# A change to a kernel

A Trainium2 kernel in raw Bass. Each change is traced through the code before it is run; then its result is given, and at the end why.

## The inputs

From the reference program:

~~~python
D_MODEL = 2048
BATCH = 1
SEQ = 256
DEPTH = 1
DEC_BATCH = 8
DEC_SEQ = 1
PAST_LEN = 1024
PAGE_SIZE = 128
N_ATTN_HEADS = 16
HEAD_DIM = 64
ATTN_WIDTH = N_ATTN_HEADS * HEAD_DIM
MOBA_BLOCK = 256
MOBA_TOPK = 3
Q_SWEEP = 16
D_INNER = D_MODEL
SSM_HEADDIM = 64
N_SSM_HEADS = D_INNER // SSM_HEADDIM
N_SSM_GROUPS = 8
D_STATE = 128
CONV_WIDTH = 4
CONV_DIM = D_INNER + 2 * N_SSM_GROUPS * D_STATE
SSD_CHUNK = 128
D_FF = -(-8 * D_MODEL // (3 * 256)) * 256
EPS = 1e-6
IN_PROJ_DIM = 3 * ATTN_WIDTH + D_INNER + CONV_DIM + N_SSM_HEADS + 2 * D_MODEL
kernel_name = "moba_mamba2_gated_parallel_decoder_step"
_drawn_inputs = setup_inputs
def setup_inputs(seed: int = 0) -> dict:
    key = jax.random.key(seed)
    ks = jax.random.split(key, 28)
    f32 = jnp.float32
    n_pages = PAST_LEN // PAGE_SIZE
    n_used = DEC_BATCH * n_pages
    n_phys = n_used + (n_used + 3) // 4
    def nrm(k, shape, scale=1.0):
        return scale * jax.random.normal(k, shape, f32)
    def gain(k, n):
        return 1.0 + 0.05 * jax.random.normal(k, (DEPTH, n), f32)
    page_table = jax.random.permutation(ks[6], n_phys)[:n_used].reshape(DEC_BATCH, n_pages).astype(jnp.int32)
    dt0 = jnp.exp(jax.random.uniform(ks[11], (DEPTH, N_SSM_HEADS), f32, math.log(1e-3), math.log(1e-1)))
    dt_bias = dt0 + jnp.log(-jnp.expm1(-dt0))
    a_log = jnp.log(jax.random.uniform(ks[12], (DEPTH, N_SSM_HEADS), f32, 1.0, 16.0))
    return {
        "x_prompt": nrm(ks[0], (BATCH, SEQ, D_MODEL)),
        "x_sample": nrm(ks[1], (DEC_BATCH, DEC_SEQ, D_MODEL)),
        "cache_k": nrm(ks[2], (DEPTH, n_phys, PAGE_SIZE, N_ATTN_HEADS, HEAD_DIM)),
        "cache_v": nrm(ks[3], (DEPTH, n_phys, PAGE_SIZE, N_ATTN_HEADS, HEAD_DIM)),
        "state_conv": nrm(ks[4], (DEPTH, DEC_BATCH, CONV_WIDTH - 1, CONV_DIM)),
        "state_ssm": nrm(ks[5], (DEPTH, DEC_BATCH, N_SSM_HEADS, SSM_HEADDIM, D_STATE), 0.3),
        "page_table": page_table,
        "norm_mix_pre": gain(ks[7], D_MODEL),
        "w_in": nrm(ks[8], (DEPTH, D_MODEL, IN_PROJ_DIM), D_MODEL ** -0.5),
        "conv_w": nrm(ks[9], (DEPTH, CONV_WIDTH, CONV_DIM), CONV_WIDTH ** -0.5),
        "conv_b": nrm(ks[10], (DEPTH, CONV_DIM), 0.01),
        "dt_bias": dt_bias,
        "a_log": a_log,
        "d_skip": 1.0 + 0.05 * jax.random.normal(ks[13], (DEPTH, N_SSM_HEADS), f32),
        "ssm_norm": gain(ks[14], D_INNER),
        "w_attn_out": nrm(ks[15], (DEPTH, ATTN_WIDTH, D_MODEL), ATTN_WIDTH ** -0.5),
        "w_ssm_out": nrm(ks[16], (DEPTH, D_INNER, D_MODEL), D_INNER ** -0.5),
        "w_out": nrm(ks[17], (DEPTH, D_MODEL, D_MODEL), D_MODEL ** -0.5),
        "norm_mix_post": gain(ks[18], D_MODEL),
        "norm_ffn_pre": gain(ks[19], D_MODEL),
        "w_gate": nrm(ks[20], (DEPTH, D_MODEL, D_FF), D_MODEL ** -0.5),
        "w_up": nrm(ks[21], (DEPTH, D_MODEL, D_FF), D_MODEL ** -0.5),
        "w_down": nrm(ks[22], (DEPTH, D_FF, D_MODEL), D_FF ** -0.5),
        "norm_ffn_post": gain(ks[23], D_MODEL),
    }
def setup_inputs(seed=0):
    import zlib
    import numpy as np
    out = dict(_drawn_inputs(seed))
    spreads = {}
    factors = {'conv_b': 3.569}
    for name, (base, spread) in spreads.items():
        noise = np.random.default_rng([zlib.crc32(name.encode()), seed]).standard_normal(out[name].shape)
        drawn = base * np.exp(spread * noise) if base else spread * noise
        out[name] = __import__('jax').numpy.asarray(drawn.astype(out[name].dtype))
    for name, factor in factors.items():
        out[name] = (out[name] * factor).astype(out[name].dtype)
    return out
~~~

## The kernel

This version passes the check below. Parts that the changes do not touch are left out, as marked.

~~~python
import concourse.bass as bass
from concourse import mybir
from contextlib import ExitStack
fp32 = mybir.dt.float32
f32r = mybir.dt.float32r
i32 = mybir.dt.int32
ALU = mybir.AluOpType
ACT = mybir.ActivationFunctionType
AX = mybir.AxisListType
P = 128
D = 2048
KT = D // P
TP = 256
NB = 8
T = TP + NB
HEADS = 16
HD = 64
AW = HEADS * HD
AT = AW // P
# ... lines 20 to 26 left out
PAST = 1024
PG = 128
NPG = PAST // PG
# ... lines 30 to 40 left out
def bass_hybrid_decoder_layer(nc, a, o):
    ctx = ExitStack()
    with ctx:
        def sem(name):
            return ctx.enter_context(nc.semaphore(name))
        base = (nc.sbuf_base + 63) // 64 * 64
# ... lines 47 to 58 left out
        ones = keep("ones", [P, P])
# ... lines 60 to 62 left out
        hmask = keep("hmask", [P, 8])
# ... lines 64 to 90 left out
        attn = at("attn", [P, AT, T], fp32, A0)
# ... lines 92 to 112 left out
        sc_flat = at("sc_flat", [P, (NPG + 1) * P + HEADS], fp32, S0)
        sc = sc_flat[:, 0:(NPG + 1) * P].rearrange("p (g b h) -> p g b h", b=NB, h=HEADS)
# ... lines 115 to 138 left out
        own_t = at("own_t", [P, NB * AT], fp32, J1 + 5376)
# ... lines 140 to 192 left out
        part = att_st[:, :, :].rearrange("p a b -> p (a b)")
# ... lines 194 to 198 left out
        side = [ctx.enter_context(nc.psum_tensor(f"side{n}", [P, 512], fp32)) for n in range(4)]
# ... lines 200 to 291 left out
        VE = [[155, 160, 166, 171], [177, 182, 187, 192], [198, 204, 209, 214], [220, 225, 229, 233]]
# ... lines 293 to 295 left out
        K_AT = [30 + int(K_PACE * m) for m in range(NB * NPG)]
        V_AT = [x for four in VE for x in four]
        names = (
# ... lines 299 to 303 left out
            "bc_turned bc_out bp_done bd_cp s2_dec s2_sum st_sum st_mul z_tanh u_done qb_in k_mul k_red sm_pe max_dve "
            "p_sub p_exp p_sum p_done v_mm vm_done vs_mm v_cp smp_cp own_done us_done un_sq un_add un_mm un_sd un_mul u_hi u_lo "
            "a_hi_done a_lo_done ao_sum ao_hi ao_lo sq_done tk_acc tk_sum tk_tr ts_dve ts_pe ts_act tk_turned tk_put tk_back tk_sd m_x1 x1_back x1_out x1_in r2_sd "
            "r2_diag r2_mm ff_tanh ff_prod ff_hi ff_lo yo_done y_out dve_self act_self gp_self").split()
        (hi_done, lo_done, mm_done, rows_in, vecs_in, state_in, cs_out, consts_made, cst_t, rows_cp,
# ... lines 309 to 313 left out
         u_done, qb_in, k_mul, k_red, sm_pe, max_dve, p_sub, p_exp, p_sum, p_done, v_mm, vm_done,
         vs_mm, v_cp, smp_cp, own_done, us_done, un_sq, un_add, un_mm, un_sd, un_mul, u_hi, u_lo, a_hi_done, a_lo_done, ao_sum, ao_hi, ao_lo, sq_done, tk_acc, tk_sum,
         tk_tr, ts_dve, ts_pe, ts_act, tk_turned, tk_put, tk_back, tk_sd, m_x1, x1_back, x1_out, x1_in, r2_sd, r2_diag, r2_mm, ff_tanh, ff_prod, ff_hi,
         ff_lo, yo_done, y_out, dve_self, act_self, gp_self) = [sem(n) for n in names]
        free_out = [sem(f"free_out{n}") for n in range(2)]
        gs_out = [sem(f"gs_out{n}") for n in range(2)]
        ct_out = sem("ct_out")
        loaded = [sem(f"loaded{s}") for s in range(LOADS)]
        x_in = [sem(f"x_in{c}") for c in range(3)]
        kv_in = [sem(f"kv_in{s}") for s in range(4)]
# ... lines 324 to 330 stand in the diff
            if v > 0:
                eng.wait_ge(s, v)
        def then(eng, ins, s, v):
            ins.then_inc(s, 1)
            eng.wait_ge(s, v)
        def all_freed(eng, kind, i):
            p = at_pair[kind, i]
# ... lines 338 to 349 left out
        def by_head(x):
            return x.rearrange("p (h d) -> p h d", d=HD)
# ... lines 352 to 370 left out
        def value_slot(m, half, e):
            i = (4 * m + 2 * half + e) % 6
            return kv[:, i, :] if i < 4 else more_v[:, i - 4, :]
# ... lines 374 to 389 left out
        def _(sp):
# ... lines 391 to 416 left out
            def page_of(b, g):
                return sp.value_load(pages[0:1, NPG * b + g:NPG * b + g + 1], min_val=0,
                                     max_val=a["cache_k"].shape[1] - 1)
            def conv_state(b):
                if b == 2:
                    sp.wait_ge(gp_self, MASKS + 1)
# ... lines 423 to 426 left out
            def key_loads(b):
                for m in range(NB * NPG):
                    if b != max(K_AT[m] - 6, ROWS[0] + 5):
                        continue
                    n, g = m // NPG, m % NPG
# ... lines 432 to 435 left out
                    if g == 0:
                        wait(sp, k_mul, NPG * (n - 1) + 1)
                        sp.dma_start(qb[:, n % 2, :], q_row[n, :].partition_broadcast(P)).then_inc(qb_in, 16)
                    src = kc[bass.ds(page_of(n, g), 1)].rearrange("g p n -> p (g n)")
                    wait(sp, k_red, m - 3)
                    sp.dma_start(page_slot(m), src).then_inc(kv_in[m % 4], 16)
            def value_loads(b):
                for m in range(16):
                    w, k = m // 4, m % 4
                    for half in range(2):
                        if b != V_AT[m] - (6, 4)[half]:
                            continue
                        if m == 0 and half == 0:
                            sp.wait_ge(k_red, NB * NPG)
                        if m == 1 and half == 0:
# ... lines 451 to 457 stand in the diff
            hs = a["state_ssm"][0].rearrange("b h p n -> b (h p) n")
            ho = o["ssm_sample"][0].rearrange("b h p n -> b (h p) n")
            def state_rows(x, n, r):
                return x[n, r * 512:(r + 1) * 512, :].rearrange("(t p) n -> p t n", p=P)
            def states(b):
                for m in range(4 * NB):
                    r, n = m // NB, m % NB
# ... lines 465 to 514 left out
            def decay_rows(b):
# ... lines 516 to 519 left out
                if b == DT + 23:
                    sp.wait_ge(rows_put, 32)
                    by_half = ex_row.rearrange("(t e) n -> e t n", e=2)
                    for e in range(2):
                        sp.dma_start(scal[e * HD:(e + 1) * HD, :, :], by_half[e].partition_broadcast(HD))\
                            .then_inc(sc_in, 16)
                for g in range(NG):
                    if b == SSD[g]:
                        if g == 0:
                            sp.wait_ge(pv_mm, AT)
# ... lines 530 to 589 left out
            for n in range(LOADS):
                if n == 0:
# ... lines 592 to 594 left out
                    continue
# ... lines 596 to 602 left out
            for n, (j, c) in enumerate(y_order):
                if n == len(y_order) - 2:
                    continue
                cols = slice(j * 512, (j + 1) * 512)
# ... lines 607 to 620 left out
        def _(gp):
# ... lines 622 to 625 left out
            def drained(ins):
                made[1] += 1
                then(gp, ins, gp_self, made[1])
            made_one(gp.memset(ident[:, :], 0.0))
            made_one(gp.affine_select(out=ident[:, :], in_=ident[:, :], compare_op=ALU.not_equal, fill=1.0, base=0,
                                      pattern=[[-1, P]], channel_multiplier=1))
            made_one(gp.memset(eps[:, :], EPS))
            made_one(gp.memset(ones[:, :], 1.0))
# ... lines 634 to 638 left out
            drained(gp.affine_select(out=upper[:, :], in_=ones[:, :], compare_op=ALU.is_ge, fill=0.0, base=0,
                                     pattern=[[1, P]], channel_multiplier=-1))
            drained(gp.memset(cmask[:, :], 0.0))
            drained(gp.affine_select(out=cmask[:, P:TP], in_=cmask[:, P:TP], compare_op=ALU.is_ge, fill=NEGF, base=0,
                                     pattern=[[-1, P]], channel_multiplier=1))
            drained(gp.memset(dmask[:, :], 0.0))
            drained(gp.affine_select(out=dmask[:, :], in_=dmask[:, :], compare_op=ALU.is_equal, fill=NEG, base=0,
                                     pattern=[[-1, 64]], channel_multiplier=1))
            drained(gp.memset(bsel[:, :], 1.0))
            for sign, off in ((1, 0), (-1, 31)):
                drained(gp.affine_select(out=bsel[:, :], in_=bsel[:, :], compare_op=ALU.is_ge, fill=0.0, base=off,
# ... lines 650 to 658 stand in the diff
            gp.wait_ge(vecs_in, 64)
            for h in range(2):
                rows = slice(h * HD, (h + 1) * HD)
                drained(gp.tensor_copy(dskip[rows, :], dsk[rows, h:SH:2]))
            gp.wait_ge(cst_turned, 1)
            gp.wait_ge(rows_cp, 3)
            olds = state_t[:, :, 0:3 * NB].rearrange("p t (b w) -> p t b w", w=3)
            for w in range(3):
                k = conv_k[:, w, :].unsqueeze(2).to_broadcast([P, CT, NB])
                drained(gp.tensor_tensor(out=sp_w[:, w], in0=olds[:, :, :, w], in1=k, op=ALU.mult))
            drained(gp.tensor_tensor(out=sp_w[:, 0], in0=sp_w[:, 0], in1=sp_w[:, 1], op=ALU.add))
            drained(gp.tensor_tensor(out=sp_w[:, 0], in0=sp_w[:, 0], in1=sp_w[:, 2], op=ALU.add))
            bias = conv_bias[:, :].unsqueeze(2).to_broadcast([P, CT, NB])
            then(gp, gp.tensor_tensor(out=spre[:, :, :], in0=sp_w[:, 0], in1=bias, op=ALU.add), spre_done, 1)
            def keys(b):
                for m in range(NB * NPG):
                    if b != K_AT[m]:
                        continue
                    n = m // NPG
                    if m % NPG == 0:
                        gp.wait_ge(qb_in, 16 * (n + 1))
                    gp.wait_ge(kv_in[m % 4], 16 * (m // 4 + 1))
                    for c in range(4):
                        cols = slice(c * 256, (c + 1) * 256)
# ... lines 683 to 688 stand in the diff
                    if d == 5:
                        gp.wait_ge(dt_act, 8)
                        gp.wait_ge(xdt_done, 2 * g + 1)
                        wait(gp, fin_mm, g)
                        wait(gp, y_mm, g)
                        w = dend[:, 0, 4 * g:4 * g + 4].unsqueeze(2).to_broadcast([P, 4, HD])
                        then(gp, gp.tensor_tensor(out=by_head(xw1[:, 0]), in0=by_head(xdt[:, 0]), in1=w, op=ALU.mult),
                             xw_done, 3 * g + 1)
                        w = cdec[:, 4 * g:4 * g + 4].unsqueeze(2).to_broadcast([P, 4, HD])
                        gp.tensor_tensor(out=by_head(xw[:, :]), in0=by_head(xw1[:, 0]), in1=w, op=ALU.mult)\
                            .then_inc(xw_done, 1)
                    if d == 6:
                        gp.wait_ge(xdt_done, 2 * g + 2)
                        w = dend[:, 1, 4 * g:4 * g + 4].unsqueeze(2).to_broadcast([P, 4, HD])
                        gp.tensor_tensor(out=by_head(xw1[:, 1]), in0=by_head(xdt[:, 1]), in1=w, op=ALU.mult)\
                            .then_inc(xw_done, 1)
# ... lines 705 to 710 stand in the diff
                return nc.scalar.activation(out, in_, f, **kw)
            self_count = [0]
            def drained(ins):
                self_count[0] += 1
                then(act, ins, act_self, self_count[0])
            def first_rounding(b):
# ... lines 717 to 720 left out
                elif blk.n == 0 or b == 1:
                    act.wait_ge(loaded[s], 16 * (blk.load // LOADS + 1))
                if b == EARLY[0]:
                    act.wait_ge(a_lo_done, AT)
# ... lines 725 to 815 left out
            def attention(b):
                for i in range(AT):
# ... lines 818 to 837 left out
                    if d == 14:
                        act.wait_ge(pv_mm, i + 1)
                        for n in range(2):
                            func(attn[:, i, n * P:(n + 1) * P], side[2 + n][:, 3 * P:4 * P]).then_inc(attn_cp, 1)
# ... lines 842 to 848 left out
            def ssd(b):
                for g in range(NG):
# ... lines 851 to 860 left out
                    if d in (7, 8):
                        c, own = d - 7, (dec_a[:, :, 0:P], dec_b[:, :, :])[d - 7]
# ... lines 863 to 869 left out
                        func(own, own, ACT.Exp, scale=-1.0).then_inc(e_done, 1)
# ... lines 871 to 892 left out
            def softmax(b):
                if b == SEL + 16:
                    act.wait_ge(p_sub, 1)
                    func(sc[:, :, :, :], sc[:, :, :, :], ACT.Exp, scale=SCALE).then_inc(p_exp, 1)
# ... lines 897 to 916 left out
            def attn_halves(b):
                if b == B_AO - 2:
                    act.wait_ge(v_cp, 4)
                    act.wait_ge(u_lo, KT)
                    for k in range(AT):
                        func(a_hi[:, k, :], attn[:, k, :]).then_inc(a_hi_done, 1)
# ... lines 923 to 931 left out
            def x1_squares(j):
# ... lines 933 to 936 left out
                if j == 0:
                    func(mtok[:, 2, 0:P], x1s, ACT.Square, accum_out=part[:, 8:9]).then_inc(ts_act, 1)
# ... lines 939 to 950 left out
            def evac(pr, i, p):
                par = p % 2
                for n in range(pr.halves):
# ... lines 954 to 965 left out
                    elif pr.kind == "ga":
                        act.wait_ge(k_mul, NB * NPG)
# ... lines 968 to 981 left out
                    elif pr.kind in ("o", "dn"):
                        base = 0 if pr.kind == "o" else KT
                        if i == 7:
                            act.wait_ge(tk_tr, base // 4 + n + 1)
                        if i == 0 and base:
                            act.wait_ge(tk_tr, 4)
                        wait(act, tk_acc, base // KT * 7 + i)
                        if i == 0:
                            wait(act, tk_sum, base // KT)
# ... lines 991 to 1042 left out
        def _(dve):
            v = nc.vector
            self_count = [0]
            def drained(ins):
                self_count[0] += 1
                then(dve, ins, dve_self, self_count[0])
# ... lines 1049 to 1072 left out
            def x_first_lo(k):
                dve.wait_ge(h_hi, k + 1)
                stt(x_lo[:, k, 0:TP], h_bank[0][k % 6][:, 0:TP], gains[:, 0, k:k + 1],
                    x_hi[:, k, 0:TP].bitcast(fp32), ALU.mult, ALU.subtract).then_inc(h_lo, 1)
            def h_lo_of(k, gain, m):
                dve.wait_ge(h_hi, KT * m + k + 1)
                stt(x_lo[:, k, 0:TP], h_bank[m][k % len(h_bank[m])][:, 0:TP], gains[:, gain, k:k + 1],
                    x_hi[:, k, 0:TP].bitcast(fp32), ALU.mult, ALU.subtract).then_inc(h_lo, 1)
# ... lines 1081 to 1091 left out
            for c in range(2):
                dve.wait_ge(x_in[c], 16)
                half = xtok[:, c, 1024:2048]
                drained(stt(junk2[:, c, :], half, 1.0, half, ALU.mult, ALU.mult, accum_out=nsum[:, 1, c:c + 1]))
# ... lines 1096 to 1102 left out
            for n in range(2):
                half = xtok[:, 1, n * 1024:(n + 1) * 1024]
                v.tensor_scalar(half, half, nrs[:, 0, 1:2], None, ALU.mult).then_inc(x_half1, 1)
# ... lines 1106 to 1138 left out
            def token_rows(b):
                for m in range(1, 5):
                    if b == ROWS[m]:
                        half = (m - 1) % 2
                        all_freed(dve, "kv"[m // 3], 2 * half + 1)
                        src, dst, ts = (kT, vT)[m // 3], (k_blocks, v_blocks)[m // 3], slice(4 * half, 4 * half + 4)
                        v.transpose(dst[:, ts, :], src[:, ts, 0:TP]).then_inc(kv_turned, 1)
            def own_scores(b):
                if b == ROWS[2] + 6:
                    dve.wait_ge(row_cp, 2)
                    dve.wait_ge(gp_self, MASKS)
                    own = sc_flat[:, NPG * P:(NPG + 1) * P].rearrange("p (q e) -> p q e", e=2)
                    drained(mul(qk[:, :], srow[:, 0, :], srow[:, 1, :]))
                    drained(v.tensor_reduce(out=own_s[:, :], in_=qk[:, :].rearrange("p (e d) -> p e d", d=HD),
                                            axis=AX.X, op=ALU.add))
                    drained(v.tensor_copy(own, dmask[:, :].unsqueeze(2).to_broadcast([P, 64, 2])))
                    v.tensor_tensor(own[0:64], own[0:64], own_s[:, :].unsqueeze(1).to_broadcast([64, 64, 2]), ALU.add)\
                        .then_inc(own_put, 1)
            def attention(b):
                for i in range(AT):
                    d = b - ATT - 5 * i
                    if d == 4:
                        dve.wait_ge(k_out, KV_OUT)
                        dve.wait_ge(gp_self, MASKS)
# ... lines 1163 to 1226 left out
            def ssd(b):
                for g in range(NG):
                    d = b - SSD[g]
                    if d in (4, 5):
# ... lines 1231 to 1234 left out
                        w = dtok[:, 0, c, 4 * g:4 * g + 4].unsqueeze(2).to_broadcast([P, 4, HD])
                        mul(by_head(xdt[:, c]), by_head(side[2 - c][:, 0:256]), w).then_inc(xdt_done, 1)
                    if d == 10:
                        dve.wait_ge(cb_mm, g + 1)
                        drained(mul(cbm[:, :].rearrange("p (c i) -> p c i", c=2),
                                    side[2][:, :].rearrange("p (c i) -> p c i", c=2)[:, :, 0:P],
                                    upper[:, :].unsqueeze(1).to_broadcast([P, 2, P])))
                        dve.wait_ge(e_done, 2 * g + 2)
                        own, past, late = dec_a[:, :, 0:P], dec_a[:, :, P:TP], dec_b[:, :, :]
                        mul(past, past, side[2][:, P:2 * P].unsqueeze(1).to_broadcast([P, 4, P]))
                        mul(own, own, cbm[:, 0:P].unsqueeze(1).to_broadcast([P, 4, P]))
                        mul(late, late, cbm[:, P:2 * P].unsqueeze(1).to_broadcast([P, 4, P])).then_inc(m_done, 1)
                    if d == Y_AT[g] - SSD[g] + 4:
                        dve.wait_ge(y_mm, g + 1)
                        for t in range(2):
                            x = u[:, 2 * g + t, 0:TP]
                            ins = stt(x, x, dskip[:, 2 * g + t:2 * g + t + 1], side[0][:, t * 256:(t + 1) * 256],
                                      ALU.mult, ALU.add)
                        ins.then_inc(y_done, 1)
            def keys(b):
                for m in range(NB * NPG):
                    if b == K_AT[m] + 2:
                        n, g = m // NPG, m % NPG
                        dve.wait_ge(k_mul, m + 1)
                        v.tensor_reduce(out=sc[:, g, n, :], in_=by_head(page_slot(m)), axis=AX.X, op=ALU.add)\
                            .then_inc(k_red, 1)
            def softmax(b):
                scp = sc[:, :, :, :].rearrange("p g b h -> p g (b h)")
                low, eq, rest = m_w[:, 4, :], m_w[:, 5, :], m_w[:, 6, :]
                every = [P, NPG + 1, P]
# ... lines 1265 to 1270 left out
                if b == SEL + 8:
# ... lines 1272 to 1275 left out
                    drained(v.tensor_scalar(rest, m_w[:, 3, :], -1.0, 1.0, ALU.mult, ALU.add))
# ... lines 1277 to 1280 left out
                if b == SEL + 9:
                    for n in range(NBLK):
                        drop = (rest if n == 0 else m_w[:, n, :]).unsqueeze(1).to_broadcast([P, 2, P])
                        drained(stt(scp[:, 2 * n:2 * n + 2], drop, NEG, scp[:, 2 * n:2 * n + 2], ALU.mult, ALU.add))
                    v.tensor_reduce(out=m_w[:, 5, :], in_=scp.rearrange("p g x -> p x g"), axis=AX.X, op=ALU.max)\
                        .then_inc(max_dve, 1)
                if b == SEL + 12:
                    dve.wait_ge(sm_pe, 3)
                    then(dve, v.tensor_reduce(out=m_w[:, 6, 0:1], in_=side[3][:, 0:P], axis=AX.X, op=ALU.max), max_dve, 4)
                    v.tensor_scalar(m_w[:, 7, :], ident[:, :], m_w[:, 6, 0:1], None, ALU.mult).then_inc(max_dve, 1)
                if b == SEL + 15:
                    dve.wait_ge(sm_pe, 4)
                    v.tensor_tensor(scp, scp, side[3][:, 0:P].unsqueeze(1).to_broadcast(every), ALU.subtract)\
# ... lines 1294 to 1298 left out
                if b == SEL + 20:
                    dve.wait_ge(sm_pe, 5)
                    drained(v.reciprocal(m_w[:, 9, :], side[3][:, 0:P]))
                    drained(mul(scp, scp, m_w[:, 9, :].unsqueeze(1).to_broadcast(every)))
                    own = sc_flat[0:64, NPG * P:(NPG + 1) * P].rearrange("p (q e) -> p e q", e=2)
                    v.tensor_reduce(out=own_p[:, :], in_=own, axis=AX.X, op=ALU.add).then_inc(p_done, 1)
                if b == SEL + 23:
                    dve.wait_ge(sm_pe, 6)
                    dve.wait_ge(smp_cp, 3)
# ... lines 1308 to 1326 stand in the diff
                    if b == STATE[m] + 1:
                        r, n, s = m // NB, m % NB, m % 3
                        dve.wait_ge(st_in[s], 32 * (m // 3 + 1))
                        wait(dve, st_sum, m)
                        c = crows[:, s].unsqueeze(2).to_broadcast([P, 2, 2, P])
                        mul(stx[:, :, :].rearrange("p (g t) n -> p g t n", g=2),
                            st[:, s].rearrange("p (g t) n -> p g t n", g=2), c).then_inc(st_mul, 1)
            def new_states(b):
                for m in range(4 * NB):
                    if b == FS[m] + 1:
                        r, n, s = m // NB, m % NB, m % 2
                        dve.wait_ge(s2_dec, m + 1)
                        for t in range(4):
                            ins = stt(st2[:, s, t, :], brows[:, s, t // 2, :], xdts[:, 4 * r + t, n:n + 1], st2[:, s, t, :],
                                      ALU.mult, ALU.add)
# ... lines 1342 to 1346 left out
            def sample_u(b):
                for r in range(4):
                    if b == max(STATE[NB * r + 7] + 3, evac_at(at_pair["z", 2 * r + 1]) + 1):
                        dve.wait_ge(st_sum, NB * (r + 1))
                        dve.wait_ge(u_done, 4 * r + 4)
                        ts = slice(4 * r, 4 * r + 4)
                        xn = u[:, ts, TP:T]
                        dve.wait_ge(bd_cp, r + 1)
                        ys = ysam[:, ts, :]
                        both = both_t[:, :].rearrange("p (t b) -> p t b", b=NB)
                        by_pair = "p (g t) b -> p g t b"
                        drained(mul(xn, xn, dskip[:, ts].unsqueeze(2).to_broadcast([P, 4, NB])))
                        drained(mul(ys, ys, scal[:, ts, NB:2 * NB]))
                        drained(mul(both.rearrange(by_pair, g=2), xdts[:, ts, :].rearrange(by_pair, g=2),
                                    bcd[:, r].unsqueeze(2).to_broadcast([P, 2, 2, NB])))
                        drained(v.tensor_tensor(ys, ys, both, ALU.add))
                        drained(v.tensor_tensor(xn, xn, ys, ALU.add))
                        drained(mul(xn, xn, zs[:, ts, :]))
                        v.tensor_scalar(xn, xn, 0.5, None, ALU.mult).then_inc(us_done, 1)
# ... lines 1366 to 1369 left out
            def u_norm(b):
# ... lines 1371 to 1373 left out
                for g in range(NG):
# ... lines 1375 to 1378 left out
                    if b == UN[g] + 5:
                        dve.wait_ge(un_sd, g + 1)
                        drained(v.reciprocal(un[:, g % 4, :], un[:, g % 4, :]))
                        for t in (2 * g, 2 * g + 1):
                            stt(u[:, t, :], u[:, t, :], gains[:, 4, t:t + 1], un[:, g % 4, :], ALU.mult, ALU.mult)\
# ... lines 1384 to 1387 left out
            def attn_halves(b):
                if b == B_AO - 2:
                    for k in range(AT):
                        dve.wait_ge(a_hi_done, k + 1)
                        v.tensor_tensor(a_lo[:, k, :], attn[:, k, :], a_hi[:, k, :].bitcast(fp32), ALU.subtract)\
                            .then_inc(a_lo_done, 1)
            def x1_chunk(j, c0=0, c1=512):
                cols = slice(j * 512 + c0, j * 512 + c1)
# ... lines 1396 to 1399 left out
                for c in range(2):
                    m = mtok[:, c, cols] if j < 3 else side[c][:, :]
                    x = x1tok[:, c, cols]
                    stt(x, m, nrs[:, 1, c:c + 1], x, ALU.mult, ALU.add).then_inc(m_x1, 1)
            def sample_columns(i):
                return v.tensor_copy(tmps[:, :, 2 * i:2 * i + 2], tmp[:, :, TP:T].rearrange("p n b -> p b n"))
            def second_norm():
# ... lines 1407 to 1411 left out
                stt(x1s, side[2][:, 0:P], nrs[:, 1, 2:3], x1s, ALU.mult, ALU.add).then_inc(ts_dve, 1)
                x1_chunk(0, P, 512)
                dve.wait_ge(ts_pe, 3)
                mul(hs, side[2][:, 256:384].rearrange("p (b t) -> p t b", t=KT),
                    gains[:, 2, :].unsqueeze(2).to_broadcast([P, KT, NB])).then_inc(ts_dve, 1)
# ... lines 1417 to 1442 left out
            def evac(pr, i, p):
# ... lines 1444 to 1446 left out
                if pr.kind == "z":
                    for n in range(2):
# ... lines 1449 to 1455 left out
                        stt(x, tmp[:, n, 0:TP], 0.5, x, ALU.mult, ALU.mult).then_inc(u_done, 1)
# ... lines 1457 to 1475 left out
                if pr.kind in ("o", "dn") and i < 7:
                    done = (7 if pr.kind == "dn" else 0) + i
                    dve.wait_ge(free_out[par], freed(p))
                    if done == 0:
                        v.tensor_copy(spread.rearrange("p (b t) -> p b t", t=KT),
                                      ident[0:NB, 0:NB].unsqueeze(2).to_broadcast([NB, NB, KT])).then_inc(ts_dve, 1)
# ... lines 1482 to 1553 left out
            for j, c in y_order:
# ... lines 1555 to 1560 left out
                stt(y, f_part(j, c), nrs[:, 3, c:c + 1], y, ALU.mult, ALU.add).then_inc(yo_done, 1)
        @block.tensor
        def _(pe):
            mm = nc.tensor.matmul
# ... lines 1565 to 1569 left out
            def products(b, blk):
# ... lines 1571 to 1585 left out
                if pr.kind == "ao" and fresh:
                    pe.wait_ge(a_lo_done, AT)
# ... lines 1588 to 1607 left out
            def fresh_products(b, blk):
# ... lines 1609 to 1613 left out
                for k in range(KG):
# ... lines 1615 to 1618 left out
                    if x == 10:
                        pe.wait_ge(ts_act, 4)
                        mm(side[2][:, 130:132], same[:, :], part[:, 8:10], start=True, stop=True).then_inc(ts_pe, 1)
# ... lines 1622 to 1670 left out
            def time_steps(b):
# ... lines 1672 to 1677 left out
                if b == DT + 6:
                    pe.wait_ge(dt_dve, 4)
                    pe.wait_ge(gp_self, MASKS)
# ... lines 1681 to 1688 left out
            def attention(b):
                for i in range(AT):
                    d = b - ATT - 5 * i
                    if d == 0:
# ... lines 1693 to 1695 left out
                        heads = [[y[x * HD:(x + 1) * HD, i, :] for y in (attn, kT)] for x in range(2)]
# ... lines 1697 to 1709 left out
                    if d == 10:
                        pe.wait_ge(v_back, 32)
                        pe.wait_ge(pt_cp, 2 * i + 2)
                        heads = [(slice(x * HD, (x + 1) * HD), slice(i * P + x * HD, i * P + (x + 1) * HD))
# ... lines 1714 to 1720 left out
            def ssd(b):
                for g in range(NG):
                    d = b - SSD[g]
                    j = g // 2
                    if b == Y_AT[g]:
                        wait(pe, y_done, g)
                        pe.wait_ge(m_done, g + 1)
                        for t in range(2):
                            heads = [(h, slice(h % 2 * HD, (h % 2 + 1) * HD)) for h in (2 * t, 2 * t + 1)]
                            early, late = slice(t * TP, t * TP + P), slice(t * TP + P, (t + 1) * TP)
                            for h, rows in heads:
                                mm(side[0][rows, early], xdt[:, 0, h * HD:(h + 1) * HD], dec_a[:, h, 0:P],
                                   start=True, stop=True)
                            for h, rows in heads:
                                mm(side[0][rows, late], xw1[:, 0, h * HD:(h + 1) * HD], dec_a[:, h, P:TP],
                                   start=True, stop=False)
                            for h, rows in heads:
                                ins = mm(side[0][rows, late], xdt[:, 1, h * HD:(h + 1) * HD], dec_b[:, h, :],
                                         start=False, stop=True)
                        ins.then_inc(y_mm, 1)
                for g in range(NG):
                    d = b - SSD[g]
                    j = g // 2
                    if d == 0:
                        pe.wait_ge(attn_cp, 2 * AT)
# ... lines 1746 to 1750 left out
                        for c in range(2):
                            cols = slice(c * P, (c + 1) * P)
                            for t in range(2):
                                turn(side[2 - c][:, t * P:(t + 1) * P], u[:, 2 * g + t, cols])
                            if c == 0 and g % 2 == 0:
                                pe.wait_ge(bp_done, j + 1)
                                mm(side[2][:, 384:384 + 2 * NB], ones[:, :], bcp[:, :, :].rearrange("p t b -> p (t b)"),
                                   start=True, stop=True)
                            turn(side[2 - c][:, 256:384], bc_tile(0, g)[:, cols]).then_inc(tr_mm, 1)
                    if d == 6:
                        pe.wait_ge(xdt_done, 2 * g + 2)
                        pe.wait_ge(bt_cp, 2 * g + 2)
                        mm(side[2][:, 0:TP], bc_tile(0, g)[:, 0:P], bc_tile(1, g)[:, 0:TP], start=True, stop=True)
                        mm(side[2][:, TP:TP + P], bc_tile(0, g)[:, P:TP], bc_tile(1, g)[:, P:TP], start=True, stop=True)\
                            .then_inc(cb_mm, 1)
                        pe.wait_ge(xw_done, 3 * g + 3)
                        for t in range(2):
                            out, cols = side[1][:, t * P:(t + 1) * P], slice(t * P, (t + 1) * P)
                            mm(out, xw[:, cols], btok[:, 0, :], start=True, stop=False)
                            ins = mm(out, xw1[:, 1, cols], btok[:, 1, :], start=False, stop=True)
                        ins.then_inc(fin_mm, 1)
            def softmax(b):
                if b in (SEL, SEL + 3):
                    n = (b - SEL) // 3
                    pe.wait_ge(attn_cp, 2 * AT)
                    if n == 0:
                        pe.wait_ge(k_red, NB * NPG)
                        pe.wait_ge(own_put, 1)
                    wait(pe, max_dve, n)
                    mm(side[3][:, :], ones[:, :], sc[:, 4 * n:4 * n + 4].rearrange("p g b h -> p (g b h)"),
# ... lines 1781 to 1784 left out
                if b == SEL + 19:
                    pe.wait_ge(p_done, 1)
                    for e in range(2):
                        ins = mm(side[3][e * HD:(e + 1) * HD, 0:64], own_p[:, e:e + 1].to_broadcast([64, HD]),
                                 ident[0:64, 0:64], start=True, stop=True)
                    ins.then_inc(sm_pe, 1)
                if b == SEL + 11:
                    pe.wait_ge(max_dve, 5)
                    mm(side[3][:, 0:P], ones[:, :], m_w[:, 7, :], start=True, stop=True).then_inc(sm_pe, 1)
                if b == SEL + 16:
                    pe.wait_ge(p_sum, 1)
                    mm(side[3][:, 0:P], ones[:, :], m_w[:, 8, :], start=True, stop=True).then_inc(sm_pe, 1)
            def values(b):
                for m in range(16):
                    if b != V_AT[m]:
                        continue
                    w, k = m // 4, m % 4
                    if k == 0:
                        pe.wait_ge(own_done, 1)
                        wait(pe, v_cp, w)
                    for half in range(2):
# ... lines 1806 to 1818 stand in the diff
                        for k in range(4):
                            ins = mm(side[3][:, 4 * k:4 * k + 4], heads[:, k * P:(k + 1) * P], bsel[:, :],
                                     start=True, stop=True)
                        ins.then_inc(vs_mm, 1)
            def u_norm(b):
                for g in range(NG):
                    if b == UN[g]:
# ... lines 1826 to 1829 left out
                        mm(u_psum(g), ones[:, :], u_sq[:, 2 * (g % 2), :], start=True, stop=True).then_inc(un_mm, 1)
            def token_sums(pr, i, p):
                if pr.kind not in ("o", "dn"):
                    return
                base, par = 0 if pr.kind == "o" else KT, p % 2
                if i == 1 and base == 0:
                    pe.wait_ge(un_sd, NG)
                    pe.wait_ge(v_cp, 4)
                if i == 7:
                    pe.wait_ge(tk_acc, 14 if base else 7)
                    for n, part in enumerate((acc[:, :], sq[:, 0, :], sq[:, 1, :])):
                        if n:
                            pe.wait_ge(sq_done, base + KT - 2 + n)
                        for c in range(2):
                            ins = mm(side[3][:, 2 * c:2 * c + 2], part[:, c * P:(c + 1) * P], ones[:, 0:2],
                                     start=(n == 0 and c == 0), stop=(n == 2), skip_group_check=True)
                    ins.then_inc(tk_sum, 1)
                if i >= 6:
                    pe.wait_ge(free_out[par], freed(p))
                    for n in range(2):
                        t = 2 * i + n
                        cols = slice(t % 4 * P, t % 4 * P + P)
# ... lines 1852 to 1854 left out
                if pr.kind == "o" and i == 1:
                    pe.wait_ge(ts_dve, 1)
                    mm(side[2][:, 0:P], spread, spread, start=True, stop=True).then_inc(ts_pe, 1)
                if i == 7:
                    pe.wait_ge(ts_dve, 6 if base else 2)
                    pe.wait_ge(ts_act, 1)
                    rep = mtok[:, 2, 2 * P:3 * P] if pr.kind == "o" else same[:, :]
                    mm(side[2][:, 128:130], rep, ones[:, 0:2], start=True, stop=True, skip_group_check=True)
                    turn(side[2][:, 0:P], tmps[:, :, :].rearrange("p b t -> p (b t)")).then_inc(ts_pe, 1)
                if pr.kind == "o" and i == 7:
# ... lines 1865 to 1867 left out
                    for k in range(8):
                        mm(gemm_ps[fresh][:, 0:TP], w_hi[:, B_FF % RING, k % KG], moving, start=True, stop=True)
                    for k in range(3):
# ... lines 1871 to 1874 left out
                        for e in range(2):
                            mm(gemm_ps[fresh][:, 0:TP], w_hi[:, B_FF % RING, e], moving, start=True, stop=True)
            def ff_norm(b):
                if b == B_FF + 5:
                    pe.wait_ge(r2_diag, 1)
                    for c in range(3):
                        cols = P if c < 2 else NB
                        ins = mm(side[0][:, c * P:c * P + cols], ones[:, :], rdiag[:, c, 0:cols], start=True, stop=True)
                    ins.then_inc(r2_mm, 1)
            def side_work(b):
# ... lines 1885 to 1889 left out
                values(b)
# ... lines 1891 to 1920 left out
~~~

## The check

Each version is built for the chip and then run in the instruction-level simulator with its race detector on. The run must end, and the outputs must be finite and agree with the reference within bounds. A version can fail by a data race, a semaphore race, a deadlock, NaN or inf, wrong values, a read of memory that it has not written, or a refusal by the build. The simulator fills memory that was never written with NaN and refuses most reads of bytes that still belong to an earlier tile. The race detector takes semaphore waits and drains, with what follows from them, as order. Queue order serves between TensorE's matmuls and transposes, except in the row-tile case below; on another engine it does not order a compute instruction's write after an earlier compute instruction's read, whatever the distance. It also counts as data races, when nothing orders them, two engines on one PSUM bank and 32-partition quadrant, reads included; two matmuls from different row tiles of one tiling mode into one bank and quadrant; and two Pool instructions in which different Q7 cores both read or both write the same 16 partitions, the cores being counted from each operand's start partition. A wait on an engine's compute instruction covers its earlier compute instructions. Most reads of SBUF or PSUM bytes last written under another tensor's name are refused, padding included.

## Change 1, to the kernel above

~~~diff
--- before.py
+++ after.py
@@ -324,7 +324,7 @@
         st_in = [sem(f"st_in{s}") for s in range(3)]
         s2_in = [sem(f"s2_in{s}") for s in range(2)]
         s2_out = [sem(f"s2_out{s}") for s in range(2)]
-        MASKS = 16
+        MASKS = 20
         def rounded(b):
             return w_ff[:, b - EARLY[0]] if b in EARLY else w_hi[:, b % RING]
         def wait(eng, s, v):
@@ -451,7 +451,11 @@
                             sp.wait_ge(p_done, 1)
                         wait(sp, v_mm, m - 1 + half)
                         if k == 1 and half == 0:
-                            wait(sp, vs_mm, w)
+                            wait(sp, vs_mm, 2 * w)
+                        elif m > 1 or half:
+                            s = 2 * m + half - 3
+                            if s >= 0:
+                                sp.wait_ge(k_red, NB * NPG + 7 * (s // NPG) + s % NPG + 1)
                         for e in range(2):
                             src = vc[bass.ds(page_of(2 * w + e, 2 * k + half), 1)].rearrange("g p n -> p (g n)")
                             sp.dma_start(value_slot(m, half, e), src).then_inc(kv_in[2 * (m % 2) + half], 16)
@@ -650,9 +654,11 @@
                                          pattern=[[-sign * 32, 4]], channel_multiplier=sign))
             drained(gp.memset(hmask[:, :], 0.0))
             drained(gp.memset(sc_end[:, :], 0.0))
-            for off in (0, 32, 72, 104):
-                drained(gp.affine_select(out=hmask[:, :], in_=hmask[:, :], compare_op=ALU.not_equal, fill=1.0,
-                                         base=-off, pattern=[[-1, 8]], channel_multiplier=1))
+            for n in range(4):
+                for e in range(2):
+                    heads = hmask[:, 4 * e:4 * e + 4]
+                    drained(gp.affine_select(out=heads, in_=heads, compare_op=ALU.not_equal, fill=1.0, base=-36 * n,
+                                             pattern=[[-1, 4]], channel_multiplier=1))
             gp.wait_ge(loaded[0], 16)
             drained(gp.memset(state_b[:, :, :], 0.0))
             gp.dma_start(o["conv_sample"][0, :, 0:2, :], a["state_conv"][0, :, 1:3, :]).then_inc(cs_out, 16)
@@ -683,6 +689,21 @@
                         ins = gp.tensor_tensor(out=page_slot(m)[:, cols], in0=page_slot(m)[:, cols],
                                                in1=qb[:, n % 2, cols], op=ALU.mult)
                     ins.then_inc(k_mul, 1)
+            def values(b):
+                for m in range(16):
+                    for half in range(2):
+                        if b != V_AT[m] - (3, 0)[half]:
+                            continue
+                        page = value_slot(m, half, 1)
+                        if m == 0 and half == 0:
+                            gp.wait_ge(p_done, 1)
+                        gp.wait_ge(kv_in[2 * (m % 2) + half], 256 + 32 * (m // 2 + 1))
+                        for c in range(4):
+                            cols = slice(c * 256, (c + 1) * 256)
+                            p = sc[:, 2 * (m % 4) + half, 2 * (m // 4) + 1, 4 * c:4 * c + 4].unsqueeze(2)
+                            ins = gp.tensor_tensor(out=by_head(page[:, cols]), in0=by_head(page[:, cols]),
+                                                   in1=p.to_broadcast([P, 4, HD]), op=ALU.mult)
+                        ins.then_inc(k_mul, 1)
             def ends(b):
                 for g in range(NG):
                     d = b - SSD[g]
@@ -705,6 +726,7 @@
             for b in range(END):
                 keys(b)
                 ends(b)
+                values(b)
         @block.scalar
         def _(act):
             def func(out, in_, f=ACT.Copy, **kw):
@@ -1308,19 +1330,28 @@
                     mul(own_t[:, :], smp[:, 2, :], side[3][:, 0:64])\
                         .then_inc(own_done, 1)
             def values(b):
+                for m in range(16):
+                    for half in range(2):
+                        w, g = m // 4, 2 * (m % 4) + half
+                        if b != V_AT[m] + (-1, 2)[half] or g == 0:
+                            continue
+                        page, s = value_slot(m, half, 1), 2 * m + half - 1
+                        dve.wait_ge(k_mul, NB * NPG + 2 * m + half + 1)
+                        if g > 1:
+                            dve.wait_ge(k_red, NB * NPG + 7 * w + g - 1)
+                        v.tensor_tensor(page, page, value_slot(s // 2, s % 2, 1), ALU.add).then_inc(k_red, 1)
                 for w in range(4):
                     if b == VE[w][3] + 4:
-                        dve.wait_ge(v_mm, 4 * (w + 1))
+                        dve.wait_ge(vs_mm, 2 * w + 1)
                         own = hmask[:, :].unsqueeze(2).to_broadcast([P, 8, HD])
                         mul(by_head(value_slot(4 * w + 3, 1, 0)[:, 0:512]), by_head(side[3][:, :]), own).then_inc(vm_done, 1)
                     if b == VE[w][3] + 7:
-                        dve.wait_ge(vs_mm, w + 1)
-                        for h in range(2):
-                            bs = slice(2 * w, 2 * w + 2)
-                            ts = slice(4 * h, 4 * h + 4)
-                            part = side[3][:, 0:16].rearrange("p (k q) -> p k q", q=4)[:, :, 2 * h:2 * h + 2]
-                            ins = v.tensor_tensor(attn[:, ts, TP + 2 * w:TP + 2 * w + 2], part, own_t[:, :].rearrange("p (b t) -> p t b", t=AT)[:, ts, bs],
-                                                  ALU.add)
+                        dve.wait_ge(vs_mm, 2 * w + 2)
+                        for e in range(2):
+                            n = 2 * w + e
+                            part = side[3][:, 8 * e:8 * e + 8].rearrange("p (k q) -> p q k", k=2)
+                            own = own_t[:, n * AT:(n + 1) * AT].rearrange("p (q k) -> p q k", k=2)
+                            ins = v.tensor_tensor(attn[:, :, TP + n].rearrange("p (q k) -> p q k", k=2), part, own, ALU.add)
                         ins.then_inc(v_cp, 1)
             def states(b):
                 for m in range(4 * NB):
@@ -1806,13 +1837,19 @@
                         g = 2 * k + half
                         pe.wait_ge(kv_in[2 * (m % 2) + half], 256 + 32 * (m // 2 + 1))
                         for n in range(4):
-                            e, part = n % 2, n // 2
-                            first_col = (g * NB + 2 * w + e) * HEADS
-                            ins = mm(side[3][32 * n:32 * n + 32, :], sc_flat[:, first_col:first_col + 32],
-                                     value_slot(m, half, e)[:, part * 512:(part + 1) * 512],
+                            first_col = (g * NB + 2 * w) * HEADS
+                            ins = mm(side[3][32 * n:32 * n + 32, 0:256], sc_flat[:, first_col:first_col + 32],
+                                     value_slot(m, half, 0)[:, n * 256:(n + 1) * 256],
                                      start=(g == 0), stop=(g == NPG - 1), skip_group_check=True)
                     ins.then_inc(v_mm, 1)
                 for w in range(4):
+                    if b == VE[w][3] + 1:
+                        pe.wait_ge(k_red, NB * NPG + 7 * (w + 1))
+                        for n in range(4):
+                            ins = mm(side[3][32 * n:32 * n + 32, 256:512], ones[:, 0:32],
+                                     value_slot(4 * w + 3, 1, 1)[:, n * 256:(n + 1) * 256], start=True, stop=True,
+                                     skip_group_check=True)
+                        ins.then_inc(vs_mm, 1)
                     if b == VE[w][3] + 3:
                         heads = value_slot(4 * w + 3, 1, 0)
                         pe.wait_ge(vm_done, w + 1)
~~~

### Trace

1. Hunks in order.
 - `MASKS` 16 to 20: the `gp_self` threshold.
 - SP value loads: `vs_mm` wait becomes `2 * w`; new `k_red` wait on the other loads.
 - Pool masks: `hmask` built by 8 selects on 4-column slices instead of 4.
 - Pool `values`: multiplies the e=1 page in place by probabilities from `sc`, increments `k_mul`.
 - Pool loop: calls `values(b)` last.
 - DVE `values`: running add over e=1 pages, increments `k_red`; new `vs_mm` thresholds; new unpacking into `attn`.
 - PE `values`: e=0 only, 256 columns per quadrant of `side[3]`; at `VE[w][3] + 1` a ones product into columns 256:512.

2. Does `MASKS` match the added selects? The old loop drained 4 times, the new one 8, a growth of 4, and 16+4=20. SP waits `gp_self, MASKS + 1`, now 21. The `state_b` memset follows the mask block, with only `loaded[0]` waited between, so it moves from 15 to 19. Each select is drained, so the in-place chain on Pool is ordered.

3. Is the e=0 mask right? `first_col = (g * NB + 2 * w) * HEADS` gives 32 stationary columns: row j<16 of each quadrant is head j of batch 2w. Quadrant n streams columns 256n onward, heads 4n..4n+3. Head 4n+c is therefore at row 32n+4n+c=36n+c, column block c. The select fills where p-36n-c=0: n=0 gives rows 0..3, n=1 gives 36..39, n=3 gives 108..111. These agree. The largest column end is (56+6)*16+32=1024, within `sc_flat`.

4. Is e=1 selected properly? `ones[:, 0:32]` puts the sum over positions in all 32 rows, so any one row serves. The mask columns 4..7 use the same 36n+c rows. DVE multiplies all 512 columns by 8 masks of 64. The values are correct in shape and weight.

5. Unpacking. PE's product k writes columns 4k+n, with row x*64+d holding head 4n+2k+x for k=0,1, and 4n+2(k-2)+x for k=2,3. The attention tile is then 2n+k'. DVE reads `8 * e:8 * e + 8` as `(k q)`, column 8e+4k+q, and writes `attn` tile `(q k)` = 2q+k. `own_t` uses n*8+2q+k, the old `(b t)` order. All three agree; for w=3, e=1 the batch is 7, column TP+7.

6. PSUM bits. The Trainium skill (PSUM page) says `first_mm` clears bits over the bank and written quadrants, not data. The ones product starts after the g=7 product in PE order, so columns 0:256 are complete sums and keep their data. The next window's g=0 waits `v_cp, w`, after DVE's read. Both products contract over all 128 partitions, so no row tiles differ. Columns 256:512 are written before DVE reads them behind `vs_mm` 2w+1.

7. Are the page slots reused too early? Let s=2m+half; the e=1 slot is (2s+1)%6: 1,3,5 in turn, so load s overwrites page s-3. The last use of page s-3 is the add of page s-2.
 - s=3 (m=1, half=1): `s` in the code is 0, wait 64+0+0+1=65, the add of g=1, which reads page 0.
 - s=4: wait 66, the add of g=2, reading page 1.
 - s=10 (m=5, half=0): page 7 is last read by the ones product, and its e=0 partner holds `heads`. This is the k==1 branch, `vs_mm` 2, the second product of window 0.
 - s=11: code s=8, wait 64+7+0+1=72, the add of page 9, reading page 8.
 - s=31: code s=28, wait 64+21+4+1=90, g=5 of w=3, reading page 28.
 - m=1, half=0 has code s=-1: slots 4 and 5 are fresh, behind `p_done`.
 No load passes early.

8. Do the adds see finished data? For m=0, half=1 DVE waits `k_mul` 66, the second Pool page, which covers page 0 too. For g>1 it waits `k_red` 64+7w+g-1, the former add; at w=1, g=2 that is 72. PE waits 71, 78, 85, 92: all seven adds per window. Visit order on DVE is V-1 then V+2, and the next page is at V+3 or later since the smallest gap is 4.

9. Pool operands. Both inputs and output are SBUF, starting at partition 0, so every core stays on its own rows. `sc[:, g, 2w+1, 4c:4c+4]` is [P,4], spread to [P,4,64]. The first page waits `p_done`, whose instruction follows the drained normalisation. `hmask`, `ones` and page bytes keep their writers' names.

10. Can different increments meet the `kv_in` waits? Keys leave 256 on each; pair s adds 32 to semaphore s%4. Pair s+4 is issued after the add of page s+2 or, in the `vs_mm` case, after the window containing s+1 ended. Either implies that Pool consumed page s. PE consumed it through `v_mm`: for s=0, load 4 waits `v_mm` 1. `k_mul` and `k_red` each stay on one engine, and the old thresholds up to 64 are reached by key work. If the key steps overlapped V_AT[0]-3=152 the numbering would break; SP's m=0 load waits `k_red` 64 and Pool's first multiply waits for `p_done`, and the printed key schedule starts at 30. K_PACE is left out.

11. Replaced wait: DVE formerly waited `v_mm` before overwriting the e=0 page. `vs_mm` 2w+1 is a later PE instruction, so it covers those reads. `heads` is then written and read behind `vm_done`, and the final products reach `vs_mm` 2w+2.

12. Deadlock by step order. For the final page of w=0: SP at 167, Pool at 171, DVE at 173, PE at 172. PE waits on DVE one step ahead; existing pairs do likewise, `vm_done` at 174 against 175 and `max_dve` at SEL+11 against SEL+12. DVE at 175 needs PE at 172, which needs DVE at 173: no cycle there. SP for m=14, half=1 sits at 225 and needs DVE at 227 (V_AT[13]+2), two steps ahead. DVE needs Pool at 225, fed by SP at 221. Whether weights reach DVE for 227 depends on the prefetch depth; the lines giving `LOADS` and the load loop are left out. The SP side begins with a `LOADS`-deep prefetch, and nothing printed closes a cycle.

13. Pool's `ends` comes before `values` in each step. It waits on `xdt_done`, and on `fin_mm` and `y_mm` from earlier groups. A `y_mm` wait could chain to PE slightly ahead, but PE's own `xw_done` wait at d==6 forces that `y_mm` earlier in PE order. Reuse of the `sc` bytes afterwards is in unprinted lines; a wait for `v_cp` 4 covers Pool's last read through `k_red`.

14. Forecast: arithmetic, slots and semaphores agree. The riskiest new access is the SP load over a summed e=1 page, closed by `sp.wait_ge(k_red, NB * NPG + 7 * (s // NPG) + s % NPG + 1)` and the `vs_mm` 2w case. The remaining risk is SP's two-step lead over unseen prefetch. A pass is expected.

Verdict before the run: it passes the check (chance of passing: 80 in 100).

### Result

The version passed the check. It also gave the right result on a Trainium2 chip.

## Why change 1 passed

A near version failed with a data race:

~~~text
RaceCondition: Single-core race (core 0)
WRITE(state_b_123) without proper synchronization with prior op WRITE(state_b_123) which is Pool instruction #32, but this WRITE is only synchronized with Pool instructions through #30. The current op is SDMA packets on HWDGE queue of SP (qSPDynamicHW) engines 0,1,2,3,4,5,6,7,8,9,10,11 (#9 on engine 0).
Prior Instruction I-3210 :  PL Memset wait:S[loaded0]>=16 out=[dt.float32@state_b_123_set:[[1024, 128], [1, 1024]]] mode=Const constant=0  update:S[gp_self]++1
[cut]
~~~

From that version to this one:

~~~diff
--- before.py
+++ after.py
@@ -325,5 +325,5 @@
         s2_in = [sem(f"s2_in{s}") for s in range(2)]
         s2_out = [sem(f"s2_out{s}") for s in range(2)]
-        MASKS = 16
+        MASKS = 20
         def rounded(b):
             return w_ff[:, b - EARLY[0]] if b in EARLY else w_hi[:, b % RING]
~~~

The easiest place to break is the count of drained Pool instructions. The old loop over `(0, 32, 72, 104)` drained four selects. The new `for n in range(4)` with `for e in range(2)` drains eight, so the `state_b` memset moves from increment 15 to increment 19 of `gp_self`. `MASKS = 20` makes SP's `sp.wait_ge(gp_self, MASKS + 1)` ask for 21, past the memset's own increment.

The near version keeps `MASKS = 16`. SP then waits for 17, which the seventh of the eight selects supplies. Its message names the earlier write as I-3210, the Memset of `state_b_123` with `update:S[gp_self]++1`, and the later one as an SP queue DMA write synchronised with Pool only through #30, short of #32. The threshold alone guarantees only the seventh select, and that is #30, two before the memset. The rule comes from the check: off TensorE, a write must be ordered after the earlier write by a wait or a drain that covers it, or by what follows from them.

The page reuse also holds. SP's `k_red` wait, or `vs_mm` at `2 * w`, covers the last read of each summed e=1 page before its slot is loaded again.

The trace in hindsight. The forecast was right. Step 2 decided it: 16 + 4 = 20, and the memset moves to 19, which the near version's wait for 17 does not reach. Step 7 has one slip: "m=1, half=0 has code s=-1". That load takes the `k == 1 and half == 0` branch, where `wait(sp, vs_mm, 2 * w)` is a wait for 0 and adds nothing; the `s` expression is never evaluated. Its conclusion that slots 4 and 5 are fresh stands. The other recounted thresholds, 65, 66, 72, 90 and 71 to 92, hold. Steps 10, 12 and 13 left doubts on unprinted lines: K_PACE, the prefetch behind SP's two-step lead, and later reuse of the `sc` bytes. The pass settles them for the simulator, and the correct chip result shows that the run there finished.

To carry over. When a change adds or removes drained instructions ahead of one that another engine awaits by a fixed semaphore count, recount the increments up to that instruction and compare the result with every threshold built from the constant.
